# A change to a kernel

A Trainium2 kernel in raw Bass. Each change is traced through the code before it is run; then its result is given, and at the end why.

## The inputs

From the reference program:

~~~python
D_MODEL = 1024
BATCH = 1
SEQ = 256
DEPTH = 2
HEAD_DIM = 64
SCALE = HEAD_DIM ** -0.5
ROPE_THETA = 10000.0
NORM_EPS = 1e-5
BAND = 128
A_HEADS = 8
A_KV_HEADS = 2
A_GROUP = A_HEADS // A_KV_HEADS
CMP_BLOCK = 32
CMP_STRIDE = 16
CMP_HIDDEN = 256
SEL_BLOCK = 64
SEL_TOPK = 16
NSA_WINDOW = 512
NSA_QBLOCK = 64
N_BRANCH = 3
B_HEADS = 8
B_KV_HEADS = 2
B_GROUP = B_HEADS // B_KV_HEADS
B_WINDOW = 128
C_HEADS = 16
C_PATTERNS = ((128, 1), (512, 4), (2048, 16))
A_Q = A_HEADS * HEAD_DIM
A_KV = A_KV_HEADS * HEAD_DIM
A_GATES = A_HEADS * N_BRANCH
B_Q = B_HEADS * HEAD_DIM
B_KV = B_KV_HEADS * HEAD_DIM
EVEN_IN = A_Q + 6 * A_KV + A_GATES + B_Q + 2 * B_KV
EVEN_MIX = A_Q + B_Q
ODD_IN = 3 * C_HEADS * HEAD_DIM
ODD_MIX = C_HEADS * HEAD_DIM
FFN_HIDDEN = -(-8 * D_MODEL // (3 * 256)) * 256
N_EVEN = (DEPTH + 1) // 2
N_ODD = DEPTH // 2
D_HEAD = 64
GRID_W = 64
Q_BLOCK = 128
RMS_EPS = 1e-6
H_A = D_MODEL // (2 * D_HEAD)
WIN_R = 8
WIN_C = 16
H_B = D_MODEL // (2 * D_HEAD)
def setup_inputs(seed=0):
    out = dict(first_inputs(seed))
    for name, value in second_inputs(seed + 1).items():
        if name != "x":
            out[name + "_2"] = value
    return out
def setup_inputs(seed=0):
    import zlib
    import numpy as np
    out = dict(_drawn_inputs(seed))
    spreads = {}
    factors = {'attn_norm': 4.511,
     'final_norm': 2.747,
     'cmp_pe_k': 8.0,
     'cmp_pe_v': 7.512,
     'sinks': 6.771,
     'gq_a_2': 6.423,
     'gk_a_2': 6.609,
     'rpb_a_2': 3.394,
     'gq_b_2': 8.0,
     'gk_b_2': 8.0,
     'g_cq_2': 8.0,
     'g_ckv_2': 5.942,
     'gq_c_2': 8.0,
     'gk_c_2': 8.0,
     'gq_d_2': 13.576,
     'lam_q1_2': 36.768,
     'lam_k1_2': 64.0,
     'lam_q2_2': 2.699,
     'lam_k2_2': 37.957,
     'gk_d_2': 4.001,
     'g_sub_d_2': 8.0}
    for name, (base, spread) in spreads.items():
        noise = np.random.default_rng([zlib.crc32(name.encode()), seed]).standard_normal(out[name].shape)
        drawn = base * np.exp(spread * noise) if base else spread * noise
        out[name] = __import__('jax').numpy.asarray(drawn.astype(out[name].dtype))
    for name, factor in factors.items():
        out[name] = (out[name] * factor).astype(out[name].dtype)
    return out
~~~

## The kernel

This version passes the check below. Parts that the changes do not touch are left out, as marked.

~~~python
import numpy as np
import concourse.bass as bass
from concourse import mybir
from contextlib import ExitStack
F32 = mybir.dt.float32
F32R = mybir.dt.float32r
BF16 = mybir.dt.bfloat16
ALU = mybir.AluOpType
ACT = mybir.ActivationFunctionType
AX = mybir.AxisListType
P = 128
T = 256
NT = T // P
D = 1024
KT = D // P
HD = 64
SCALE = HD ** -0.5
FFN = 2816
FT = FFN // P
NEG = -1.0e30
EPS_1, EPS_2 = 1e-5, 1e-6
MLA_D = 96
LAM_INIT = 0.8 - 0.6 * float(np.exp(-0.3))
CMP = T // 16 - 1
UNIT = 1024
RING = 8
AHEAD = 4
def cut(lo, hi):
    return [(a, min(512, hi - a)) for a in range(lo, hi, 512)]
COLS = {
# ... lines 31 to 41 left out
    def chunk(name, c, tiles, width):
        per = max(k for k in (1, 2, 4, 8) if k * width <= UNIT and tiles % k == 0)
        for k in range(0, tiles, per):
            out.append((name, c, k, per, width))
    def projection(name, which=None):
# ... lines 47 to 71 left out
UNITS = stream()
FIRST, LAST = {}, {}
# ... lines 74 to 76 left out
DENSE, _d = {}, 0
# ... lines 78 to 80 left out
    DENSE[_name] = _d
    _d += _n
FILL, _f = {}, 0
# ... lines 84 to 86 left out
    FILL[_name] = _f
    _f += _n
NORM_HI = {"norm0": 0, "norm1": 4, "norm2": 8, "norm3": 12, "norm5": 16, "norm6": 20}
STAGES = ("attn0", "attn1", "attn2", "attn3")
# ... lines 91 to 96 stand in the diff
    TAB[_name] = (_c, _n)
# ... lines 98 to 106 left out
def net(nc, a, out):
    ctx = ExitStack()
    sems = {}
    def sem(name):
        if name not in sems:
            sems[name] = ctx.enter_context(nc.semaphore(name))
        return sems[name]
    BASE = 16896
    cursor = [BASE]
    def place(name, shape, dtype=F32, at=None):
        size = 2 if dtype == BF16 else 4
        for n in shape[1:]:
            size *= n
        where = cursor[0] if at is None else at
        t = nc.alloc_sbuf_tensor_at(name, shape, dtype, offset=where)
        if at is None:
            cursor[0] = where + (size + 31) // 32 * 32
        return t
    x = place("x", [P, NT, D])
    hT_hi = place("hT_hi", [P, KT, T], F32R)
    hT_lo = place("hT_lo", [P, KT, T], F32R)
# ... lines 128 to 134 left out
    gb = place("gb", [P, D])
# ... lines 136 to 138 left out
    small = place("small", [P, 736])
    w2 = place("w2", [P, 2, 192])
    pe_sb = place("pe_sb", [P, 2, 16])
    gsub = place("gsub", [P, 1])
# ... lines 143 to 148 left out
    hA = place("hA", [P, NT, D])
    tmp = place("tmp", [P, 1536])
    extra = place("extra", [P, 3584])
    reg = place("reg", [P, 24, T])
    prob_at = cursor[0]
# ... lines 154 to 156 left out
    hid_hi = place("hid_hi", [P, FT, T], F32R, at=phase_at)
# ... lines 158 to 165 stand in the diff
    TB, OB, SUM = 4, 6, 3
    tab = lambda n: table[:, TAB[n][0]:TAB[n][0] + TAB[n][1]]
    ident = tab("ident")
# ... lines 169 to 173 left out
    gain = lambda n: gains[:, GAIN[n][0]:GAIN[n][0] + GAIN[n][1]]
# ... lines 175 to 177 left out
    gT = z[:, 4608:6656].rearrange("p (k t) -> p k t", k=KT)
# ... lines 179 to 184 left out
    lo_q = extra[:, 0:1536].rearrange("p (t n) -> p t n", t=NT)
# ... lines 186 to 199 stand in the diff
    esink = small[:, 280:296].rearrange("p (h t) -> p h t", t=NT)
    lam = small[:, 296:300]
    cm, cden, cfac = small[:, 300:316], small[:, 316:332], small[:, 332:348]
    cexp = small[:, 352:592]
# ... lines 204 to 210 stand in the diff
    acc_free = [sem("acc_free_0"), sem("acc_free_1")]
    t_filled = sem("t_filled")
    t_drained = [sem("t_drained_even"), sem("t_drained_odd")]
    t_hi = sem("t_hi")
    scores_ready, max_ready, exp_ready = sem("scores_ready"), sem("max_ready"), sem("exp_ready")
    probs_ready, pv_done = sem("probs_ready"), sem("pv_done")
    mix_prod, mix_hi, mix_lo = sem("mix_prod"), sem("mix_hi"), sem("mix_lo")
    even_up, silu_ready, hid_ready = sem("even_up"), sem("silu_ready"), sem("hid_ready")
    hid32_ready, hid_hi_ready = sem("hid32_ready"), sem("hid_hi_ready")
    def unit_parts(n):
        name, c, k0, ks, w = UNITS[n]
# ... lines 222 to 237 left out
    def halves(n):
        _, _, _, ks, w = UNITS[n]
        return tuple(t[:, n % RING, 0:ks * w].rearrange("p (k n) -> p k n", k=ks) for t in (w_hi, w_lo))
# ... lines 241 to 257 left out
        w, buf, lo = {"qp": (P, z0, 0), "qr": (P, hA, 0), "bq": (P, z0, 1304), "q": (P, z1, 0), "k": (P, z1, 1024),
                      "qa": (P, z2, 0), "ka": (P, z2, 512), "qb": (P, z2, 1536), "qd": (P, z3, 416),
                      "kd": (P, z3, 928), "qc": (MLA_D, lo_q, 0), "kc": (MLA_D, hA, 0)}[kind]
        return buf[:, t, lo + i * w:lo + (i + 1) * w]
    def pair_row(stage, kind, h):
        lo = HD * (h % 2)
        return reg[lo:lo + HD, BLOCK[stage][kind, h // 2], :]
    def dup_row(stage, kind, h, like):
        lo = HD * (like % 2)
# ... lines 267 to 336 left out
    def norm_dst(stage):
        def f(buf, k):
            t, k4 = k // 2, 4 * (k % 2)
            return buf[:, k4:k4 + 4, t * P:(t + 1) * P]
        return f
# ... lines 342 to 356 stand in the diff
        chain = [0]
        def link(ins):
            chain[0] += 1
            ins.then_inc(sem("pool_chain"), 1)
            pool.wait_ge(sem("pool_chain"), chain[0])
# ... lines 362 to 371 stand in the diff
            src = z0[:, t, 512:768].rearrange("p (h d) -> p h d", d=HD)
# ... lines 373 to 383 stand in the diff
            for u in range(6):
                dr = u - 2 - half
                src = bass.AP(rp.tensor, rp.offset + (dr + 7) * 31 + 15 - 63, [[1, 64], [15 * 31, 8], [1, 64]])
                pool.dma_start(bias_na[64 * half:64 * half + 64, :, u, :], src).then_inc(sem("bias_in"), 16)
                n_bias += 16
        pool.wait_ge(sem("bias_in"), n_bias)
        for half in range(2):
# ... lines 391 to 398 left out
        pool.sem_inc(sem("bias_ready"), 1)
        power("qa", hrs[:, 0:16], hss[:, 0:16], 16)
# ... lines 401 to 415 stand in the diff
        split_to = [0]
        def split(upto):
            for u in range(split_to[0], min(upto, len(UNITS))):
                act.wait_ge(slot_full[u % RING], LANDED[u])
                if u >= RING:
                    act.wait_ge(units_used, u - RING + 1)
                size = UNITS[u][3] * UNITS[u][4]
                n.activation(w_hi[:, u % RING, 0:size], w_raw[:, u % RING, 0:size], ACT.Copy).then_inc(hi_ready, 1)
            split_to[0] = max(split_to[0], min(upto, len(UNITS)))
        def load_gain(k, wait, dst=None):
# ... lines 426 to 437 stand in the diff
                act.wait_ge(t_filled, f + 1)
                n.activation(norm_dst(stage)(hT_hi, k), ps[:, TB + f % 2, :].rearrange("p (b t) -> p b t", b=4),
                             ACT.Copy).then_inc(t_hi, 1)
# ... lines 441 to 448 left out
        def take(name, c, dst, dense=None, done=None):
# ... lines 450 to 453 left out
        def chunk(name, c, buf):
            done = LAST[name, c]
            split(done + AHEAD)
            take(name, c, (buf, *COLS[name][0][c]), done=done)
# ... lines 458 to 482 left out
        def attention(stage):
            inst, i0, f0 = INST[stage], INST0[stage], FILL[stage]
            base = next_units(stage)
            for s in range(len(inst) + LAG + 4):
# ... lines 487 to 501 left out
                if 0 <= j < len(inst) and (f0 + j) % 2 == 0:
# ... lines 503 to 507 left out
                    n.activation(probT[:, i % 2, 0:w], ps[:, TB, 0:w], ACT.Copy).then_inc(t_drained[0], 1)
                e = s - LAG - 3
                if e >= 0 and e < len(inst) and inst[e]["ends"]:
# ... lines 511 to 516 stand in the diff
                act.wait_ge(pv_done, INST0[stage] + e + 1)
# ... lines 518 to 532 left out
               .then_inc(sem("small_in"), 16)
# ... lines 534 to 540 stand in the diff
        n.activation(ident_r[:, :], ident, ACT.Copy)
        n.activation(mask_b[:, :, :], masks[:, 0:2, :], ACT.Copy)
        n.activation(logc[:, 0, :], masks[:, 2, :], ACT.Copy).then_inc(sem("narrow"), 1)
# ... lines 544 to 555 left out
        chunk("w_in_e", 4, z0)
# ... lines 557 to 574 stand in the diff
        attention("attn0")
        def projection_out(name):
# ... lines 577 to 587 stand in the diff
            chunk("w_qkv_o", c, z1)
            if 1 <= c < 5:
# ... lines 590 to 602 stand in the diff
            act.wait_ge(sem(name + "_in"), 1)
            n.activation(tmp_heads(src), src, ACT.Square).then_inc(sem(name + "_sq"), 1)
# ... lines 605 to 615 left out
        gate_chunks("w_in_e_2", (5, 6), DENSE["gate_e"])
# ... lines 617 to 623 stand in the diff
        squares("qd", heads(z3[:, :, 416:928]), 8)
        for k in range(2):
            f = FILL["lora"] + k
            act.wait_ge(t_filled, f + 1)
# ... lines 628 to 633 left out
        for c, (lo, w) in enumerate(cut(0, 768)):
# ... lines 635 to 638 left out
        for c, (lo, w) in enumerate(cut(0, 1024)):
# ... lines 640 to 647 left out
            act.wait_ge(sem(name + "_in"), 1)
# ... lines 649 to 654 left out
    def _(dve):
# ... lines 656 to 658 left out
        def link(ins):
            chain[0] += 1
            ins.then_inc(sem("dve_chain"), 1)
            dve.wait_ge(sem("dve_chain"), chain[0])
        def signal(ins, name, k=1):
            ins.then_inc(sem(name), 1)
            dve.wait_ge(sem(name), k)
        def split(upto):
            for u in range(split_to[0], min(upto, len(UNITS))):
                dve.wait_ge(hi_ready, u + 1)
                size = UNITS[u][3] * UNITS[u][4]
# ... lines 670 to 695 stand in the diff
                if f % 2:
                    dve.wait_ge(t_filled, f + 1)
# ... lines 698 to 703 left out
        def take(d, buf, lo, w, done):
            dve.wait_ge(units_used, done)
            v.tensor_copy(buf[:, 1, lo:lo + w], ps[:, 2 * (d % 2) + 1, 0:w]).then_inc(acc_free[1], 1)
        def chunk(name, c, buf):
            done = LAST[name, c]
# ... lines 709 to 725 stand in the diff
            sh = [P, NT, H, half]
# ... lines 727 to 747 left out
        def attention(stage, at_step=None):
# ... lines 749 to 805 left out
        def mix_low(stage, e):
# ... lines 807 to 818 left out
# ... lines 819 to 831 stand in the diff
        chunk("w_in_e", 1, z0)
        rotate(heads(z0[:, :, 768:896]), [kd[:, :, 4:6, 0, :], kd[:, :, 4:6, 1, :]], rope, 2, 32)
        dve.sem_inc(sem("ks_ready"), 1)
# ... lines 835 to 837 left out
        dve.sem_inc(sem("kw_ready"), 1)
        drain("prep0", range(4, 7))
# ... lines 840 to 846 stand in the diff
                    pr = slice(64 * l2, 64 * l2 + 64)
# ... lines 848 to 862 left out
        link(v.tensor_scalar(small[:, 200:248], small[:, 200:248], 1.0, None, ALU.add))
# ... lines 864 to 869 stand in the diff
# ... lines 870 to 883 left out
        link(v.tensor_reduce(out=cm, in_=ce, axis=AX.X, op=ALU.max))
# ... lines 885 to 887 left out
        link(v.tensor_reduce(out=cden, in_=ce, axis=AX.X, op=ALU.add))
# ... lines 889 to 897 left out
        f = FILL["cmp_p"]
# ... lines 899 to 915 stand in the diff
                sec = heads(z1[:, :, 512 * c:512 * c + 512])
                rotate(sec, [sec], rope_q if c < 2 else rope, 8, 32)
                dve.sem_inc(sem("qk1_ready"), 1)
# ... lines 919 to 933 stand in the diff
            sq = tmp_heads(src)
# ... lines 935 to 938 left out
        def head_scale(name, at, H, w, src, g=None):
            dve.wait_ge(sem(name + "_rstd"), 1)
# ... lines 941 to 997 left out
        dve.sem_inc(sem("kb_ready"), 1)
# ... lines 999 to 1007 stand in the diff
                link(v.tensor_tensor_reduce(out=tmp[:, 0:w], in0=z3[:, t, lo:lo + w], in1=z3[:, t, lo:lo + w],
                                            scale=1.0 / w, scalar=0.0, op0=ALU.mult, op1=ALU.add,
                                            accum_out=hss[:, 2 * t + k:2 * t + k + 1]))
        signal(v.tensor_scalar(hss[:, 0:4], hss[:, 0:4], EPS_2, None, ALU.add), "lora_ms")
        for k in range(2):
            link(v.tensor_tensor_reduce(out=tmp[:, 0:HD], in0=gain(f"lam_q{k + 1}_2"), in1=gain(f"lam_k{k + 1}_2"),
                                        scale=1.0, scalar=0.0, op0=ALU.mult, op1=ALU.add,
# ... lines 1015 to 1026 left out
        for k in range(2):
            f = FILL["lora"] + k
            dve.wait_ge(sem("lora_hi"), k + 1)
            v.tensor_tensor(lr_lo[:, 2 * k:2 * k + 2, :].rearrange("p b t -> p (b t)"), ps[:, TB + f % 2, :],
                            lr_hi[:, 2 * k:2 * k + 2, :].rearrange("p b t -> p (b t)").bitcast(F32), ALU.subtract)\
             .then_inc(t_drained[f % 2], 1)
# ... lines 1033 to 1038 stand in the diff
        chunk("w_in_o_2", 2, z3)
        head_stats("kd", 20, 8, HD, kd_)
        split(LAST["w_cq_b_2", 0] + AHEAD)
        for c, (lo, w) in enumerate(cut(0, 768)):
# ... lines 1043 to 1047 left out
        for c, (lo, w) in enumerate(cut(0, 1024)):
# ... lines 1049 to 1059 left out
        for name, src, at in (("qc", qh, 0), ("kc", kcat, 16)):
            dve.sem_inc(sem(name + "_in"), 1)
# ... lines 1062 to 1067 left out
        for src, ro, gn in ((qh, 0, "gq_c_2"), (kcat, 16, "gk_c_2")):
# ... lines 1069 to 1074 left out
            dve.sem_inc(sem("mla_ready"), 1)
        split(LAST["w_in_o_2", 5] + AHEAD)
# ... lines 1077 to 1106 stand in the diff
        def open_fill(f):
            if f >= 2:
                pe.wait_ge(t_drained[f % 2], f // 2)
        def drained(f):
            pe.wait_ge(t_drained[0], (f + 2) // 2)
            pe.wait_ge(t_drained[1], (f + 1) // 2)
        def transpose_blocks(stage, fills):
            for k in fills:
                f = FILL[stage] + k
                open_fill(f)
                for b, (kind, i) in enumerate(PREP[stage][2 * k:2 * k + 2]):
                    for t in range(NT):
                        src = source(kind, i, t)
                        ins = m.transpose(ps[0:src.shape[1], TB + f % 2, b * T + t * P:b * T + t * P + P], src, ident)
# ... lines 1121 to 1135 stand in the diff
            return m.matmul(o, lhs[0], rhs[1], start=False, stop=stop)
        def chunk(name, c, dense, lhs=(hT_hi, hT_lo), tiles=KT):
# ... lines 1138 to 1143 stand in the diff
                        pe.wait_ge(acc_free[t], dense - 1)
                    for k in range(ks):
                        kk = k0 + k
                        l = tuple(b[:, kk, t * P:(t + 1) * P] for b in lhs)
                        ins = product(ps[:, 2 * (dense % 2) + t, 0:w], l, (wh[:, k, :], wl[:, k, :]),
                                      kk == 0, kk == tiles - 1)
                ins.then_inc(units_used, 1)
# ... lines 1151 to 1179 left out
        def ffn(layer):
            for c in range(FT // 2):
                first, last = FIRST[f"gu{layer}", c], LAST[f"gu{layer}", c]
                pe.wait_ge(lo_ready, last)
                for j in (2 * c, 2 * c + 1):
# ... lines 1185 to 1187 left out
                    for gate in range(2):
                        for u in range(first, last):
                            wh, wl = halves(u)
# ... lines 1191 to 1196 stand in the diff
                            if gate and j % 2:
                                ins.then_inc(units_used, 1)
# ... lines 1199 to 1217 stand in the diff
                if s < len(inst):
# ... lines 1219 to 1264 left out
                if at_step:
# ... lines 1266 to 1272 stand in the diff
        pe.wait_ge(sem("q0_ready"), 1)
# ... lines 1274 to 1283 left out
        for t in range(NT):
            pe.wait_ge(acc_free[t], d + 5)
        for s, name in enumerate(("cmp_k_w1", "cmp_v_w1")):
# ... lines 1287 to 1301 stand in the diff
            ins = m.matmul(ps[:, KC, 0:2 * CMP], w2[:, f, 0:128], h1k[:, f, :], start=f == 0, stop=f == 1)
        ins.then_inc(sem("kc"), 1)
        pe.wait_ge(sem("h1v"), 1)
# ... lines 1305 to 1328 left out
        drained(f)
        pe.wait_ge(sem("vc_sb"), 1)
        pe.wait_ge(sem("narrow"), 1)
# ... lines 1332 to 1339 stand in the diff
        from_norm(2, "norm2")
# ... lines 1341 to 1404 left out
        for t in range(NT):
            pe.wait_ge(acc_free[t], DENSE["gate_o"] + 4)
# ... lines 1407 to 1415 stand in the diff
        project_out("w_out_o_2", 28)
    ctx.close()
def rotation(angles, signs, scale=1.0):
# ... lines 1419 to 1432 left out
    count = (i - j <= 128).astype(int) + ((i - j) % 4 == 0) + ((i - j) % 16 == 0)
# ... lines 1434 to 1463 left out
~~~

## The check

Each version is built for the chip and then run in the instruction-level simulator with its race detector on. The run must end, and the outputs must be finite and agree with the reference within bounds. A version can fail by a data race, a semaphore race, a deadlock, NaN or inf, wrong values, a read of memory that it has not written, or a refusal by the build. The simulator fills memory that was never written with NaN and refuses most reads of bytes that still belong to an earlier tile.

## Change 1, to the kernel above

~~~diff
--- before.py
+++ after.py
@@ -91,6 +91,7 @@
 INST0 = {"attn0": 0, "attn1": 24, "attn2": 40, "attn3": 56}
 PAIR0 = {"attn0": 0, "attn1": 8, "attn2": 16, "attn3": 24}
 LAG = 2
+TAIL = 4
 TAB, _c = {}, 0
 for _name, _n in [("ident", 128), ("masks", 1152), ("cmask", 32), ("rope", 256), ("rope_q", 256), ("rope_ax", 256),
                   ("rope_mla", 128), ("rope_part", 64)]:
@@ -158,8 +159,8 @@
     hid_lo = place("hid_lo", [P, FT, T], F32R, at=phase_at + 4 * FT * T)
     silu_g = place("silu_g", [P, 2, T], at=phase_at + 8 * FT * T)
     hid32 = place("hid32", [P, 2, T], at=phase_at + 8 * FT * T + 2048)
-    bt_hi = place("bt_hi", [P, 2, 16, 2 * CMP], F32R, at=prob_at)
-    bt_lo = place("bt_lo", [P, 2, 16, 2 * CMP], F32R, at=prob_at + 3840)
+    bt_hi = place("bt_hi", [P, 2, 16, 32], F32R, at=prob_at)
+    bt_lo = place("bt_lo", [P, 2, 16, 32], F32R, at=prob_at + 4096)
     lr_hi = place("lr_hi", [P, 4, T], F32R, at=prob_at)
     lr_lo = place("lr_lo", [P, 4, T], F32R, at=prob_at + 4096)
     ps = ctx.enter_context(nc.psum_tensor("ps", [P, 8, 512], F32))
@@ -186,14 +187,17 @@
     lo_kv = extra[:, 1536:3584].rearrange("p (t n) -> p t n", t=NT)
     kcat = hA[:, :, 0:768].rearrange("p t (h d) -> p t h d", d=MLA_D)
     h1v = hA[:, 0, 512:1024].rearrange("p (f u h c) -> p f u h c", f=2, u=2, h=4)
+    h1 = tmp[0:32, 1024:1536]
     vbd = hA[:, 1, 512:1024].rearrange("p (u n) -> p u n", u=2)
     od = z[:, 0:1024].rearrange("p (h t) -> p h t", h=4)
     ones = extra[:, 0:P]
     gain_final = prob[:, 0:2, :].rearrange("p b n -> p (b n)")
     tm = lambda h, w=HD: tmp[:, 0:NT * h * w].rearrange("p (t h d) -> p t h d", t=NT, h=h)
+    odp = z[:, 0:1024].rearrange("p (f n) -> p f n", f=2)
+    od_sq = tmp[:, 512:1536].rearrange("p (f n) -> p f n", f=2)
     tmp_heads = lambda ap: tm(ap.shape[2], ap.shape[3])
     bc = lambda ap, shape: ap.to_broadcast(shape)
-    ss, ms, rstd = small[:, 0:2], small[:, 2:4], small[:, 4:6]
+    ss, ms, rstd = small[:, 0:4], small[:, 4:6], small[:, 6:8]
     halfs = small[:, 8:72]
     hss, hrs = small[:, 72:136], small[:, 136:200]
     gates = small[:, 200:248].rearrange("p (t h b) -> p t h b", t=NT, h=8)
@@ -204,7 +208,7 @@
     nsink, ldot = small[:, 592:600], small[:, 600:602]
     h1k = small[:, 604:664].rearrange("p (f n) -> p f n", f=2)
     kcT = small[:, 664:694]
-    H1, KC, VC, CS = ((2, 3), (0, 1)), 6, 7, 0
+    H1, HT, KC, VC, CS = 2, 1, 6, 7, 0
     slot_full = [sem(f"slot_full_{s}") for s in range(RING)]
     hi_ready, lo_ready = sem("hi_ready"), sem("lo_ready")
     units_used = sem("units_used")
@@ -342,15 +346,19 @@
     block = ctx.enter_context(nc.Block())
     @block.sync
     def _(sp):
-        sp.dma_start(x[:, :, :], a["x"][0].rearrange("(t p) n -> p t n", p=P)).then_inc(sem("x_in"), 16)
+        for t in range(NT):
+            sp.dma_start(x[:, t, :], a["x"][0, t * P:(t + 1) * P, :]).then_inc(sem(f"x{t}_in"), 16)
         for n in range(len(UNITS)):
             if n >= RING:
                 sp.wait_ge(units_used, n - RING + 1)
             for dst, src in unit_parts(n):
                 sp.dma_start(dst, src).then_inc(slot_full[n % RING], 16)
-        sp.wait_ge(sem("x_final"), 1)
-        sp.dma_start(out[0].rearrange("(t p) n -> p t n", p=P), x[:, :, :]).then_inc(sem("stored"), 16)
-        sp.wait_ge(sem("stored"), 16)
+        for c in range(2):
+            for t in range(NT):
+                sp.wait_ge(acc_free[t], DENSE["w_out_o_2"] + c + 1)
+                cols = slice(c * 512, c * 512 + 512)
+                sp.dma_start(out[0, t * P:(t + 1) * P, cols], x[:, t, cols]).then_inc(sem("stored"), 16)
+        sp.wait_ge(sem("stored"), 64)
     @block.gpsimd
     def _(pool):
         g = nc.gpsimd
@@ -362,10 +370,15 @@
         def power(name, o, i, n):
             pool.wait_ge(sem(name + "_ms"), 1)
             g.tensor_tensor(o, i, halfs[:, 0:n], ALU.pow).then_inc(sem(name + "_rstd"), 1)
+        def norm_power(k):
+            for t in range(NT):
+                pool.wait_ge(sem(f"norm{k}_ms"), t + 1)
+                g.tensor_tensor(rstd[:, t:t + 1], ms[:, t:t + 1], halfs[:, 0:1], ALU.pow)\
+                 .then_inc(sem(f"norm{k}_rstd"), 1)
         link(g.memset(halfs, -0.5))
-        power("norm0", rstd, ms, 2)
+        norm_power(0)
         g.memset(extra[:, 2560:3072], 0.0).then_inc(sem("zeros"), 1)
-        pool.wait_ge(sem("norm0_used"), 1)
+        pool.wait_ge(t_filled, FILL["norm0"] + 4)
         g.memset(hA[:, :, 512:1024], 0.0).then_inc(sem("zeros"), 1)
         for t in range(NT):
             pool.wait_ge(acc_free[t], DENSE["w_in_e"] + 2)
@@ -373,11 +386,14 @@
             for c in range(2):
                 ins = g.tensor_copy(kd[:, t, 0:4, c, :], src)
         ins.then_inc(sem("cmp_dup"), 1)
-        power("norm1", rstd, ms, 2)
-        power("norm2", rstd, ms, 2)
-        power("norm3", rstd, ms, 2)
-        power("norm4", rstd, ms, 2)
-        power("norm5", rstd, ms, 2)
+        norm_power(1)
+        norm_power(2)
+        norm_power(3)
+        for t in range(NT):
+            for k in (4, 5):
+                pool.wait_ge(sem(f"norm{k}_ms"), t + 1)
+                g.tensor_tensor(rstd[:, t:t + 1], ms[:, t:t + 1], halfs[:, 0:1], ALU.pow)\
+                 .then_inc(sem(f"norm{k}_rstd"), 1)
         rp = a["rpb_a_2"]
         n_bias = 0
         for half in range(2):
@@ -401,15 +417,23 @@
         power("ka", hrs[:, 16:32], hss[:, 16:32], 16)
         power("qb", hrs[:, 32:48], hss[:, 32:48], 16)
         power("kb", hrs[:, 48:52], hss[:, 48:52], 4)
-        power("norm6", rstd, ms, 2)
+        norm_power(6)
         power("lora", hrs[:, 0:4], hss[:, 0:4], 4)
         power("qd", hrs[:, 4:20], hss[:, 4:20], 16)
         power("kd", hrs[:, 20:36], hss[:, 20:36], 16)
         power("mla", hrs[:, 0:32], hss[:, 0:32], 32)
+        pool.wait_ge(sem("gsub_ready"), 1)
+        for t in range(NT):
+            pool.wait_ge(acc_free[t], DENSE["gate_o"] + 4)
+        gd = gT[:, 4:8, :].rearrange("p (f h) t -> p f (h t)", f=2)
+        link(g.tensor_scalar(gd, gd, gsub[:, 0:1], None, ALU.mult))
         for hf in range(2):
-            pool.wait_ge(sem("od_ms"), hf + 1)
-            g.tensor_tensor(tmp[:, 1024:1536], tmp[:, 1024:1536], bc(halfs[:, 0:1], [P, 512]), ALU.pow)\
-             .then_inc(sem("od_rstd"), 1)
+            pool.wait_ge(mix_hi, PAIR0["attn3"] + 2 * hf + 2)
+            if hf == 0:
+                link(g.memset(ones, 1.0))
+            link(g.tensor_tensor(od_sq[:, hf, :], odp[:, hf, :], odp[:, hf, :], ALU.mult))
+            pool.sem_inc(sem("od_sq"), 1)
+        g.tensor_tensor(odp, odp, gd, ALU.mult).then_inc(sem("od_gated"), 1)
     @block.scalar
     def _(act):
         n = nc.scalar
@@ -426,12 +450,22 @@
             name, r = NORM_G[k]
             src = a[name][r:r + 1, :] if name != "final_norm" else a[name].rearrange("(o n) -> o n", o=1)
             if wait is not None:
-                act.wait_ge(sem(f"norm{wait}_h"), 2)
+                act.wait_ge(sem(f"norm{wait}_h"), 4)
             act.dma_start(gb[:, :] if dst is None else dst, src.partition_broadcast(P))\
                .then_inc(sem(f"gain{k}_in"), 16)
-        def square_sum(k):
-            act.wait_ge(sem(f"norm{k}_x"), 1)
-            n.activation(hA[:, 0, :], x[:, 0, :], ACT.Square, accum_out=ss[:, 0:1]).then_inc(sem(f"norm{k}_ss"), 1)
+        def square(k, t, c, ready, count):
+            act.wait_ge(ready, count)
+            cols = slice(c * 512, c * 512 + 512)
+            n.activation(hA[:, t, cols], x[:, t, cols], ACT.Square, scale=D ** -0.5,
+                         accum_out=ss[:, 2 * t + c:2 * t + c + 1]).then_inc(sem(f"norm{k}_ss"), 1)
+        def squares_out(name, k):
+            for c in range(2):
+                for t in range(NT):
+                    square(k, t, c, acc_free[t], DENSE[name] + c + 1)
+        def squares_down(layer, k):
+            for t in range(NT):
+                for c in range(2):
+                    square(k, t, c, acc_free[t], DENSE[f"down{layer}"] + c + 1)
         def norm_high(stage):
             for k in range(4):
                 f = FILL[stage] + k
@@ -511,6 +545,14 @@
                     mix_high(stage, e)
                 if s >= 3 and s % 2:
                     split(base + min(RING, (s - 1) // 2))
+                if stage == "attn3" and s == 16:
+                    act.wait_ge(sem("od_ms"), 2)
+                    n.activation(tmp[:, 512:1536], tmp[:, 512:1536], ACT.Sqrt).then_inc(sem("od_rms"), 1)
+                if stage == "attn3" and s in (18, 19):
+                    hf = s - 18
+                    act.wait_ge(sem("od_normed"), hf + 1)
+                    n.activation(hT_hi[:, 4 + 2 * hf:6 + 2 * hf, :].rearrange("p h t -> p (h t)"), odp[:, hf, :],
+                                 ACT.Copy).then_inc(sem("od_hi"), 1)
         def mix_high(stage, e):
             p = inst_pair(stage, e)
             if stage in ("attn0", "attn1"):
@@ -534,7 +576,9 @@
         act.dma_start(pe_sb[:, 0, :], a["cmp_pe_k"]).then_inc(sem("small_in"), 16)
         act.dma_start(pe_sb[:, 1, :], a["cmp_pe_v"]).then_inc(sem("small_in"), 16)
         act.dma_start(gsub[:, :], a["g_sub_d_2"].rearrange("o n -> n o")).then_inc(sem("small_in"), 16)
-        square_sum(0)
+        for t in range(NT):
+            for c in range(2):
+                square(0, t, c, sem(f"x{t}_in"), 16)
         split(4)
         act.wait_ge(sem("table_in"), 16)
         n.activation(ident_b[:, :], ident, ACT.Copy)
@@ -557,18 +601,11 @@
         done = LAST["cmp_k_w1", 0]
         split(done + AHEAD)
         act.wait_ge(units_used, done)
-        for f in range(2):
-            ins = n.activation(h1k[:, f, :], ps[:, H1[0][f], 0:2 * CMP], ACT.Silu)
-        ins.then_inc(sem("h1k"), 1)
+        n.activation(h1[:, 0:256], ps[0:32, H1, 0:256], ACT.Silu).then_inc(sem("h1"), 1)
         done = LAST["cmp_v_w1", 0]
         split(done + AHEAD)
         act.wait_ge(units_used, done)
-        act.wait_ge(sem("zeros"), 2)
-        for f in range(2):
-            for u in range(2):
-                ins = n.activation(h1v[:, f, u, :, 0:CMP],
-                                   bc(ps[:, H1[1][f], CMP * u:CMP * u + CMP].unsqueeze(1), [P, 4, CMP]), ACT.Silu)
-        ins.then_inc(sem("h1v"), 1)
+        n.activation(h1[:, 256:512], ps[0:32, H1 + 1, 0:256], ACT.Silu).then_inc(sem("h1"), 1)
         drain("prep0", range(8, 11))
         act.wait_ge(sem("cmp_shift"), 1)
         n.activation(cexp, cexp, ACT.Exp).then_inc(sem("cmp_exp"), 1)
@@ -577,11 +614,11 @@
             for c in range(2):
                 split(LAST[name, c] + AHEAD)
         projection_out("w_out_e")
-        square_sum(1)
+        squares_out("w_out_e", 1)
         norm_high("norm1")
         load_gain(2, 1)
         ffn(0)
-        square_sum(2)
+        squares_down(0, 2)
         norm_high("norm2")
         load_gain(3, 2)
         for c in range(6):
@@ -590,13 +627,16 @@
                 drain("prep1", range(2 * c - 2, 2 * c))
         attention("attn1")
         projection_out("w_out_o")
-        square_sum(3)
+        squares_out("w_out_o", 3)
         norm_high("norm3")
         load_gain(5, 3)
         load_gain(4, 3, dst=gain_final)
         ffn(1)
-        square_sum(4)
-        square_sum(5)
+        for t in range(NT):
+            for c in range(2):
+                square(4, t, c, acc_free[t], DENSE["down1"] + c + 1)
+            for c in range(2):
+                square(5, t, c, sem("norm4_h"), 2 * t + c + 1)
         norm_high("norm5")
         load_gain(6, 5)
         def squares(name, src, count):
@@ -617,7 +657,7 @@
         drain("prep2", range(4, 7))
         attention("attn2")
         projection_out("w_out_e_2")
-        square_sum(6)
+        squares_out("w_out_e_2", 6)
         norm_high("norm6")
         chunk("w_in_o_2", 0, z3)
         chunk("w_in_o_2", 1, z3)
@@ -670,26 +710,38 @@
                 v.tensor_tensor(w_lo[:, u % RING, 0:size], w_raw[:, u % RING, 0:size],
                                 w_hi[:, u % RING, 0:size].bitcast(F32), ALU.subtract).then_inc(lo_ready, 1)
             split_to[0] = max(split_to[0], min(upto, len(UNITS)))
-        def norm(k, eps, transposed=True, g=None):
-            link(v.tensor_tensor_reduce(out=hA[:, 1, :], in0=x[:, 1, :], in1=x[:, 1, :], scale=1.0, scalar=0.0,
-                                        op0=ALU.mult, op1=ALU.add, accum_out=ss[:, 1:2]))
-            dve.wait_ge(sem(f"norm{k}_ss"), 1)
-            signal(v.tensor_scalar(ms, ss, 1.0 / D, eps, ALU.mult, ALU.add), f"norm{k}_ms")
-            dve.wait_ge(sem(f"norm{k}_rstd"), 1)
-            dve.wait_ge(sem(f"gain{k}_in"), 16)
-            for t in range(NT):
-                dst = hA[:, t, :] if transposed else x[:, t, :]
-                v.scalar_tensor_tensor(out=dst, in0=x[:, t, :], scalar=rstd[:, t:t + 1],
-                                       in1=gb[:, :] if g is None else g, op0=ALU.mult, op1=ALU.mult)\
-                 .then_inc(sem(f"norm{k}_h"), 1)
-            dve.wait_ge(sem(f"norm{k}_h"), 2)
-        def norm_low(stage):
-            for k in range(4):
-                f = FILL[stage] + k
-                dve.wait_ge(t_hi, NORM_HI[stage] + k + 1)
-                dst = norm_dst(stage)
-                v.tensor_tensor(dst(hT_lo, k), ps[:, TB + f % 2, :].rearrange("p (b t) -> p b t", b=4),
-                                dst(hT_hi, k).bitcast(F32), ALU.subtract).then_inc(t_drained[f % 2], 1)
+        def stats(k, t, eps, pieces):
+            dve.wait_ge(sem(f"norm{k}_ss"), pieces)
+            v.scalar_tensor_tensor(out=ms[:, t:t + 1], in0=ss[:, 2 * t:2 * t + 1], scalar=eps,
+                                   in1=ss[:, 2 * t + 1:2 * t + 2], op0=ALU.add, op1=ALU.add)\
+             .then_inc(sem(f"norm{k}_ms"), 1)
+        def scale(k, t, q, dst=None, g=None):
+            dve.wait_ge(sem(f"norm{k}_rstd"), t + 1)
+            if t == 0 and q == 0:
+                dve.wait_ge(sem(f"gain{k}_in"), 16)
+            cols = slice(q * 512, q * 512 + 512)
+            v.scalar_tensor_tensor(out=(hA if dst is None else dst)[:, t, cols], in0=x[:, t, cols],
+                                   scalar=rstd[:, t:t + 1], in1=(gb if g is None else g)[:, cols],
+                                   op0=ALU.mult, op1=ALU.mult).then_inc(sem(f"norm{k}_h"), 1)
+        def low(stage, k):
+            f = FILL[stage] + k
+            dve.wait_ge(t_hi, NORM_HI[stage] + k + 1)
+            dst = norm_dst(stage)
+            v.tensor_tensor(dst(hT_lo, k), ps[:, TB + f % 2, :].rearrange("p (b t) -> p b t", b=4),
+                            dst(hT_hi, k).bitcast(F32), ALU.subtract).then_inc(t_drained[f % 2], 1)
+        def norm_first(k, eps, pieces):
+            stats(k, 0, eps, pieces)
+            scale(k, 0, 0)
+            scale(k, 0, 1)
+        def norm_second(k, eps):
+            stage = f"norm{k}"
+            stats(k, 1, eps, 4)
+            low(stage, 0)
+            scale(k, 1, 0)
+            low(stage, 1)
+            scale(k, 1, 1)
+            low(stage, 2)
+            low(stage, 3)
         def drain(stage, fills):
             for k in fills:
                 f = FILL[stage] + k
@@ -709,17 +761,22 @@
             split(done + AHEAD)
             take(DENSE[name] + c, buf, *COLS[name][0][c], done)
             wait_taken(name, c + 1)
-        def add_residual(name, k, done):
-            for t in range(NT):
-                for c in range(2):
-                    d = DENSE[name] + c
-                    if t == 0:
-                        dve.wait_ge(units_used, done[c])
-                    v.tensor_tensor(x[:, t, c * 512:c * 512 + 512], x[:, t, c * 512:c * 512 + 512],
-                                    ps[:, 2 * (d % 2) + t, :], ALU.add).then_inc(acc_free[t], 1)
-                dve.wait_ge(acc_free[t], DENSE[name] + 2)
-                if t == 0 and k is not None:
-                    dve.sem_inc(sem(f"norm{k}_x"), 1)
+        def add(name, t, c):
+            d = DENSE[name] + c
+            cols = slice(c * 512, c * 512 + 512)
+            v.tensor_tensor(x[:, t, cols], x[:, t, cols], ps[:, 2 * (d % 2) + t, :], ALU.add)\
+             .then_inc(acc_free[t], 1)
+        def added(name, t):
+            dve.wait_ge(acc_free[t], DENSE[name] + 2)
+        def add_down(layer, t):
+            name = f"down{layer}"
+            if t == 0:
+                dve.wait_ge(sem("down_first"), layer + 1)
+            else:
+                dve.wait_ge(units_used, LAST[name, FT - 1])
+            add(name, t, 0)
+            add(name, t, 1)
+            added(name, t)
         def rotate(src, dst_list, rt_, H, half):
             t_ = tm(H, 2 * half)
             cos, sin = rt_[:, :, 0, :], rt_[:, :, 1, :]
@@ -819,13 +876,11 @@
             dve.wait_ge(mix_hi, p + 1)
             k = mix_tile(stage, p)
             v.tensor_tensor(hT_lo[:, k, :], src, hT_hi[:, k, :].bitcast(F32), ALU.subtract).then_inc(mix_lo, 1)
-        dve.wait_ge(sem("x_in"), 16)
-        dve.sem_inc(sem("norm0_x"), 1)
-        norm(0, EPS_1)
+        norm_first(0, EPS_1, 2)
+        norm_second(0, EPS_1)
         split(4)
         dve.wait_ge(sem("narrow"), 1)
         link(v.tensor_tensor(logc[:, 1, :], masks[:, 2, :], logc[:, 0, :].bitcast(F32), ALU.subtract))
-        norm_low("norm0")
         chunk("w_in_e", 0, z0)
         rotate(heads(z0[:, :, 0:512]), [heads(hA[:, :, 0:512])], rope_q, 8, 32)
         dve.sem_inc(sem("q0_ready"), 1)
@@ -840,7 +895,8 @@
         dve.wait_ge(t_drained[0], (FILL["prep0"] + 6 + 1) // 2)
         dve.wait_ge(t_drained[1], (FILL["prep0"] + 6) // 2)
         dve.wait_ge(sem("small_in"), 96)
-        bt32 = tmp[:, 0:960].rearrange("p (s l n) -> p s l n", s=2, l=16)
+        bt32 = tmp[:, 0:1024].rearrange("p (s l n) -> p s l n", s=2, l=16)
+        link(v.memset(tmp[:, 0:1024], 0.0))
         for s in range(2):
             for u in range(2):
                 for l2 in range(2):
@@ -864,6 +920,16 @@
         link(v.reciprocal(small[:, 200:248], small[:, 200:248]))
         split(LAST["cmp_v_w1", 0])
         drain("prep0", range(8, 11))
+        dve.wait_ge(sem("h1_T"), 1)
+        dve.wait_ge(sem("zeros"), 2)
+        for f in range(2):
+            ins = v.tensor_copy(h1k[:, f, :], ps[:, HT, 32 * f:32 * f + 2 * CMP])
+        ins.then_inc(sem("h1k"), 1)
+        for f in range(2):
+            for u in range(2):
+                lo = 64 + 32 * f + CMP * u
+                ins = v.tensor_copy(h1v[:, f, u, :, 0:CMP], bc(ps[:, HT, lo:lo + CMP].unsqueeze(1), [P, 4, CMP]))
+        ins.then_inc(sem("h1v"), 1)
         dve.wait_ge(sem("kc"), 1)
         v.tensor_scalar(kcT, ps[:, KC, 0:2 * CMP], SCALE, None, ALU.mult).then_inc(sem("kc_sb"), 1)
         dve.wait_ge(sem("vc"), 1)
@@ -899,17 +965,27 @@
         dve.wait_ge(t_filled, f + 1)
         v.tensor_copy(pcT.rearrange("p u q -> p (u q)"), ps[:, TB + f % 2, :]).then_inc(t_drained[f % 2], 1)
         attention("attn0")
-        def projection_out(name, k):
-            split(LAST[name, 0] + AHEAD)
+        def projection_out(name, index, k, eps):
             split(LAST[name, 1] + AHEAD)
-            add_residual(name, k, [LAST[name, c] for c in range(2)])
-        projection_out("w_out_e", 1)
-        norm(1, EPS_1)
-        norm_low("norm1")
+            dve.wait_ge(units_used, LAST[name, 0])
+            for t in range(NT):
+                add(name, t, 0)
+            dve.wait_ge(sem("out_first"), index)
+            add(name, 0, 1)
+            if k is not None:
+                added(name, 0)
+                norm_first(k, eps, 3)
+            dve.wait_ge(units_used, LAST[name, 1])
+            add(name, 1, 1)
+            if k is not None:
+                added(name, 1)
+                norm_second(k, eps)
+        projection_out("w_out_e", 1, 1, EPS_1)
         ffn(0)
-        add_residual("down0", 2, [LAST["down0", FT - 1]] * 2)
-        norm(2, EPS_1)
-        norm_low("norm2")
+        add_down(0, 0)
+        norm_first(2, EPS_1, 2)
+        add_down(0, 1)
+        norm_second(2, EPS_1)
         for c in range(6):
             chunk("w_qkv_o", c, z1)
             if c < 4:
@@ -919,15 +995,18 @@
             if 1 <= c < 5:
                 drain("prep1", range(2 * c - 2, 2 * c))
         attention("attn1")
-        projection_out("w_out_o", 3)
-        norm(3, EPS_1)
-        norm_low("norm3")
+        projection_out("w_out_o", 2, 3, EPS_1)
         ffn(1)
-        add_residual("down1", 4, [LAST["down1", FT - 1]] * 2)
-        norm(4, EPS_1, transposed=False, g=gain_final)
-        dve.sem_inc(sem("norm5_x"), 1)
-        norm(5, EPS_2)
-        norm_low("norm5")
+        for t in range(NT):
+            add_down(1, t)
+            stats(4, t, EPS_1, 2 * t + 2)
+            scale(4, t, 0, dst=x, g=gain_final)
+            scale(4, t, 1, dst=x, g=gain_final)
+            if t == 0:
+                dve.wait_ge(sem("norm4_h"), 2)
+                norm_first(5, EPS_2, 2)
+        dve.wait_ge(sem("norm4_h"), 4)
+        norm_second(5, EPS_2)
         def head_stats(name, at, H, w, src):
             dve.sem_inc(sem(name + "_in"), 1)
             dve.wait_ge(sem(name + "_sq"), 1)
@@ -999,9 +1078,7 @@
         split(LAST["w_in_e_2", 6] + AHEAD)
         drain("prep2", range(4, 7))
         attention("attn2")
-        projection_out("w_out_e_2", 6)
-        norm(6, EPS_2)
-        norm_low("norm6")
+        projection_out("w_out_e_2", 3, 6, EPS_2)
         chunk("w_in_o_2", 0, z3)
         for t in range(NT):
             for k, (lo, w) in enumerate(((0, 256), (256, 128))):
@@ -1033,6 +1110,7 @@
         link(v.tensor_scalar(gain("gq_c_2"), gain("gq_c_2"), float(MLA_D) ** -0.5, None, ALU.mult))
         link(v.tensor_scalar(gain("gq_d_2"), gain("gq_d_2"), SCALE, None, ALU.mult))
         link(v.tensor_scalar(gsub[:, :], gsub[:, :], 1.0 - LAM_INIT, None, ALU.mult))
+        dve.sem_inc(sem("gsub_ready"), 1)
         head_scale("qd", 4, 8, HD, qd_, gain("gq_d_2"))
         rotate(qd_[:, :, :, 0:16], [qd_[:, :, :, 0:16]], rope_part, 8, 8)
         dve.sem_inc(sem("qd_ready"), 1)
@@ -1077,30 +1155,22 @@
         drain("prep3", range(4, 12))
         def sub_norm(s):
             for hf in range(2):
-                if s == 14 + 2 * hf:
+                if s == 12 + 3 * hf:
+                    dve.wait_ge(sem("od_sum"), hf + 1)
+                    v.tensor_scalar(od_sq[:, hf, :], ps[:, SUM, :], 1.0 / P, EPS_2, ALU.mult, ALU.add)\
+                     .then_inc(sem("od_ms"), 1)
+                if s == 17 + hf:
+                    dve.wait_ge(sem("od_rms"), 1)
+                    link(v.reciprocal(od_sq[:, hf, :], od_sq[:, hf, :]))
                     if hf == 0:
-                        dve.wait_ge(mix_hi, PAIR0["attn3"] + 4)
-                        link(v.memset(ones, 1.0))
-                    o_ = od[:, 2 * hf:2 * hf + 2, :]
-                    sq = tmp[:, 512:1024].rearrange("p (h t) -> p h t", h=2)
-                    signal(v.tensor_tensor(sq, o_, o_, ALU.mult), "od_sq", hf + 1)
-                if s == 15 + 2 * hf:
-                    dve.wait_ge(sem("od_sum"), hf + 1)
-                    var = tmp[:, 1024:1536]
-                    signal(v.tensor_scalar(var, ps[:, SUM, :], 1.0 / P, EPS_2, ALU.mult, ALU.add), "od_ms", hf + 1)
-                    dve.wait_ge(sem("od_rstd"), hf + 1)
-                    o_ = od[:, 2 * hf:2 * hf + 2, :].rearrange("p h t -> p (h t)")
-                    g_ = gT[:, 4 + 2 * hf:6 + 2 * hf, :].rearrange("p h t -> p (h t)")
-                    link(v.tensor_tensor(var, var, o_, ALU.mult))
-                    link(v.scalar_tensor_tensor(out=o_, in0=var, scalar=gsub[:, 0:1], in1=g_, op0=ALU.mult,
-                                                op1=ALU.mult))
-                    hi_ = hT_hi[:, 4 + 2 * hf:6 + 2 * hf, :].rearrange("p h t -> p (h t)")
-                    lo_ = hT_lo[:, 4 + 2 * hf:6 + 2 * hf, :].rearrange("p h t -> p (h t)")
-                    link(v.tensor_copy(hi_, o_))
-                    signal(v.tensor_tensor(lo_, o_, hi_.bitcast(F32), ALU.subtract), "od_done", hf + 1)
+                        dve.wait_ge(sem("od_gated"), 1)
+                    signal(v.tensor_tensor(odp[:, hf, :], odp[:, hf, :], od_sq[:, hf, :], ALU.mult), "od_normed", hf + 1)
+                if s == 19 + hf:
+                    dve.wait_ge(sem("od_hi"), hf + 1)
+                    hi_, lo_ = (b[:, 4 + 2 * hf:6 + 2 * hf, :].rearrange("p h t -> p (h t)") for b in (hT_hi, hT_lo))
+                    v.tensor_tensor(lo_, odp[:, hf, :], hi_.bitcast(F32), ALU.subtract).then_inc(sem("od_done"), 1)
         attention("attn3", sub_norm)
-        projection_out("w_out_o_2", None)
-        dve.sem_inc(sem("x_final"), 1)
+        projection_out("w_out_o_2", 4, None, None)
     @block.tensor
     def _(pe):
         m = nc.tensor
@@ -1121,15 +1191,21 @@
                 ins.then_inc(t_filled, 1)
         def from_norm(k, stage):
             for t in range(NT):
-                pe.wait_ge(sem(f"norm{k}_h"), t + 1)
                 for q in range(2):
+                    pe.wait_ge(sem(f"norm{k}_h"), 2 * t + q + 1)
                     f = FILL[stage] + 2 * t + q
                     open_fill(f)
                     for b in range(4):
                         kt = 4 * q + b
                         ins = m.transpose(ps[:, TB + f % 2, b * P:b * P + P], hA[:, t, kt * P:(kt + 1) * P], ident)
                     ins.then_inc(t_filled, 1)
-            drained(FILL[stage] + 3)
+            drained(FILL[stage] + 2)
+            late[0] = FILL[stage] + 3
+        late = [None]
+        def tile_ready(kk):
+            if kk >= 4 and late[0] is not None:
+                drained(late[0])
+                late[0] = None
         def product(o, lhs, rhs, start, stop):
             m.matmul(o, lhs[1], rhs[0], start=start, stop=False)
             m.matmul(o, lhs[0], rhs[0], start=False, stop=False)
@@ -1138,6 +1214,7 @@
             for u in range(FIRST[name, c], LAST[name, c]):
                 pe.wait_ge(lo_ready, u + 1)
                 _, _, k0, ks, w = UNITS[u]
+                tile_ready(k0 + ks - 1)
                 wh, wl = halves(u)
                 for t in range(NT):
                     if k0 == 0 and dense >= 2:
@@ -1191,6 +1268,7 @@
                             lo = 256 * gate + P * (j % 2)
                             for k in range(2):
                                 kk = UNITS[u][2] + k
+                                tile_ready(kk)
                                 ins = product(ps[:, g % 4, T * gate:T * gate + T],
                                               (wh[:, k, lo:lo + P], wl[:, k, lo:lo + P]),
                                               (hT_hi[:, kk, :], hT_lo[:, kk, :]), kk == 0, kk == KT - 1)
@@ -1199,19 +1277,26 @@
                     if j % 2 == 0:
                         ins.then_inc(even_up, 1)
             d = DENSE[f"down{layer}"]
-            for j in range(FT):
+            def down(j, t):
                 u = FIRST[f"down{layer}", j]
                 pe.wait_ge(lo_ready, u + 1)
-                if j == 0:
-                    pe.wait_ge(hid_ready, (layer + 1) * FT)
                 wh, wl = halves(u)
                 for half in range(2):
-                    for t in range(NT):
-                        cols = slice(half * 512, half * 512 + 512)
-                        l = tuple(b[:, j, t * P:(t + 1) * P] for b in (hid_hi, hid_lo))
-                        ins = product(ps[:, 2 * ((d + half) % 2) + t, :], l, (wh[:, 0, cols], wl[:, 0, cols]),
-                                      j == 0, j == FT - 1)
+                    cols = slice(half * 512, half * 512 + 512)
+                    l = tuple(b[:, j, t * P:(t + 1) * P] for b in (hid_hi, hid_lo))
+                    ins = product(ps[:, 2 * ((d + half) % 2) + t, :], l, (wh[:, 0, cols], wl[:, 0, cols]),
+                                  j == 0, j == FT - 1)
+                return ins
+            pe.wait_ge(hid_ready, (layer + 1) * FT)
+            for j in range(FT - TAIL):
+                for t in range(NT):
+                    ins = down(j, t)
                 ins.then_inc(units_used, 1)
+            for j in range(FT - TAIL, FT):
+                ins = down(j, 0)
+            ins.then_inc(sem("down_first"), 1)
+            for j in range(FT - TAIL, FT):
+                down(j, 1).then_inc(units_used, 1)
         def attention(stage, at_step=None):
             inst, i0, f0 = INST[stage], INST0[stage], FILL[stage]
             for s in range(len(inst) + LAG + 1):
@@ -1266,7 +1351,6 @@
                     at_step(s)
         pe.wait_ge(sem("table_in"), 16)
         from_norm(0, "norm0")
-        pe.sem_inc(sem("norm0_used"), 1)
         d = DENSE["w_in_e"]
         chunk("w_in_e", 0, d)
         chunk("w_in_e", 1, d + 1)
@@ -1287,15 +1371,19 @@
             for u in range(FIRST[name, 0], LAST[name, 0]):
                 pe.wait_ge(lo_ready, u + 1)
                 wh, wl = halves(u)
-                for f in range(2):
-                    for k in range(4):
-                        l = UNITS[u][2] + k
-                        cols = slice(f * P, f * P + P)
-                        ins = product(ps[:, H1[s][f], 0:2 * CMP], (wh[:, k, cols], wl[:, k, cols]),
-                                      (bt_hi[:, s, l, :], bt_lo[:, s, l, :]), l == 0, l == 15)
+                for k in range(4):
+                    l = UNITS[u][2] + k
+                    ins = product(ps[0:32, H1 + s, 0:256], (bt_hi[:, s, l, :], bt_lo[:, s, l, :]),
+                                  (wh[:, k, :], wl[:, k, :]), l == 0, l == 15)
                 ins.then_inc(units_used, 1)
         pe.wait_ge(sem("b_ready"), 1)
         transpose_blocks("prep0", range(8, 11))
+        pe.wait_ge(sem("h1"), 2)
+        for s in range(2):
+            for f in range(2):
+                lo = 32 * (2 * s + f)
+                ins = m.transpose(ps[:, HT, lo:lo + 32], h1[:, 256 * s + P * f:256 * s + P * f + P], ident[0:32, 0:32])
+        ins.then_inc(sem("h1_T"), 1)
         pe.wait_ge(sem("h1k"), 1)
         pe.wait_ge(sem("small_in"), 96)
         for f in range(2):
@@ -1332,8 +1420,21 @@
         attention("attn0")
         def project_out(name, pairs):
             pe.wait_ge(mix_lo, pairs)
-            for c in range(2):
-                chunk(name, c, DENSE[name] + c)
+            chunk(name, 0, DENSE[name])
+            d = DENSE[name] + 1
+            for t in range(NT):
+                pe.wait_ge(acc_free[t], d - 1)
+                for u in range(FIRST[name, 1], LAST[name, 1]):
+                    pe.wait_ge(lo_ready, u + 1)
+                    wh, wl = halves(u)
+                    for k in range(2):
+                        kk = UNITS[u][2] + k
+                        l = tuple(b[:, kk, t * P:(t + 1) * P] for b in (hT_hi, hT_lo))
+                        ins = product(ps[:, 2 * (d % 2) + t, :], l, (wh[:, k, :], wl[:, k, :]), kk == 0, kk == KT - 1)
+                    if t:
+                        ins.then_inc(units_used, 1)
+                if t == 0:
+                    ins.then_inc(sem("out_first"), 1)
         project_out("w_out_e", 8)
         from_norm(1, "norm1")
         ffn(0)
@@ -1407,9 +1508,11 @@
         drained(FILL["prep3"] + 11)
         def sub_norm(s):
             for hf in range(2):
-                if s == 14 + 2 * hf:
+                if s == 11 + 3 * hf:
                     pe.wait_ge(sem("od_sq"), hf + 1)
-                    m.matmul(ps[:, SUM, :], ones[:, :], tmp[:, 512:1024], start=True, stop=True)\
+                    if hf:
+                        pe.wait_ge(sem("od_ms"), 1)
+                    m.matmul(ps[:, SUM, :], ones[:, :], od_sq[:, hf, :], start=True, stop=True)\
                      .then_inc(sem("od_sum"), 1)
         attention("attn3", sub_norm)
         pe.wait_ge(sem("od_done"), 2)
~~~

### Trace

**Step 1. Hunks in order.**
- Constants: `TAIL = 4`. `bt_hi`/`bt_lo` padded from 30 to 32 columns, `bt_lo` at +4096. `h1` is `tmp[0:32, 1024:1536]`. `odp`, `od_sq` are views of `z` and `tmp`. `ss` is four columns, `ms` 4:6, `rstd` 6:8. `H1, HT` are banks 2/3 and 1.
- sync: `x` loads as two DMAs (`x0_in`, `x1_in`) and stores as four, on `acc_free`.
- gpsimd: `norm_power` per row tile; the second zeros memset waits on `t_filled`; the sub-norm's squares and gate product move here.
- scalar: all squares, in half-row pieces; one Silu per compression branch; Sqrt and the `hT_hi` copy for the sub-norm.
- vector: `stats`, `scale`, `low`, split residual adds, `h1k`/`h1v` copies, new `sub_norm`.
- tensor: late drain of fill 3, swapped compression operands plus four transposes, second output chunk and down tail split by `t`.

**Step 2. Norm statistics.** `scale=D ** -0.5` makes each piece sum(x²)/1024; `stats` computes ss0 + eps + ss1, the mean plus eps. `small` columns 0:4, 4:6, 6:8 end where `halfs` begins at 8. Norm 0 has pieces (t0,c0),(t0,c1),(t1,c0),(t1,c1); waits of 2 and 4 match. After `squares_out` the order is (c0,t0),(c0,t1),(c1,t0),(c1,t1); tile 0 is complete at 3, which `norm_first(k, eps, 3)` asks for. `squares_down` is t-outer, so 2 and 4. The counts agree.

**Step 3. Can ACT's junk squares in `hA` hit a reader?** For `w_out_e`, `square(1,0,0)` waits `acc_free[0]` at DENSE+1. That add follows `units_used` of chunk 0, after PE's `mix_lo` wait, so attention's reads of `hA` are over. `scale` overwrites a tile only after its `rstd`, hence after its `ss` pieces. Ordered.

**Step 4. Norms 4 and 5 share `ss`, `ms`, `rstd`.** ACT runs (4,0,0),(4,0,1),(5,0,0),(5,0,1),(4,1,·),(5,1,·). `square(5,0,0)` waits `norm4_h` 1; `scale(4,0,0)` needed `norm4_rstd`, so `stats(4,0)` had already read `ss`. DVE waits `norm4_h` 2 before `norm_first(5)`, so `rstd[:,0]` has been read before Pool rewrites it at `norm5_ms` 1. Pool alternates 4,5 for t=0 and then t=1, the order in which DVE signals. `add_down(1,1)` follows `norm_first(5)`, and ACT's (4,1,0) waits for it; nothing ahead of it on DVE needs that ACT instruction. In-place `x` is read by norm 5 only after the `norm4_h` waits of 2 and 4. No cycle or stale value.

**Step 5. Transposes and late drain.** Fill 0 needs `norm_h` 1, fill 1 needs 2, fill 2 needs 3 and the drain of fill 0, fill 3 needs 4 and the drain of fill 1. DVE issues low 0, scale (1,0), low 1, scale (1,1), low 2, low 3: each fill finds its input. `drained(FILL+2)` covers both halves of t=0 and tiles 0–3 of t=1. Fill 3 writes tiles 4–7 of t=1; `tile_ready` blocks any `kk >= 4` until it drains, in both `chunk` and `ffn`. `norm_high` cannot overwrite `hT` under the preceding projection: its `t_filled` comes from PE transposes behind those matmuls, and the Trainium skill states matmuls complete in program order.

**Step 6. Ring with late `units_used`.** Output chunk 1 is four units of two tiles, and t=0 uses all four without releasing one. DVE's `split(LAST+AHEAD)` ends at unit LAST+3, needing `units_used` ≥ LAST−4: chunk 0 exactly. The down tail withholds the last four units; 18 are released, again LAST−4. Even a split four ahead does not deadlock, and RING=8 holds 4+4.

**Step 7. PSUM in the split passes.** After `out_first`, DVE reads bank 2·(d%2) while PE writes bank 2·(d%2)+1. After `down_first`, DVE reads banks 0 and 2 while PE writes 1 and 3. No shared bank. PE's `acc_free[t] >= d-1` frees the bank used by dense d−2.

**Step 8. Compression.** `bt32` is 2·16·32=1024 floats, zeroed with `link`; so the two padding columns are not NaN. `bt_hi` takes 4096 bytes, ending where `bt_lo` starts. The conversion lines are left out. The product gives [32,256] in banks 2 and 3: bt is [128,32] stationary, weights [128,256] moving. Silu goes to disjoint halves of `h1`. Transposes take [32,128] to [128,32] with `ident[0:32,0:32]`, at columns 0, 32, 64, 96 of bank 1; PE waited `acc_free` d+5 before these banks. DVE reads 30 columns at 0 and 32 for k, and at 64+32f+15u for v: matching. It waits `h1_T` and `zeros` 2 first. ACT's Silus depend only on splits and `units_used`, and precede its drain of fills 8–10, so PE's `h1` wait is met.

**Step 9. Sub-norm cycle.** Pool squares pair hf at `mix_hi` PAIR0+2 and +4. PE s=11 sums into bank 3; DVE s=12 reads it and signals `od_ms` 1; PE s=14 waits that before reusing bank 3; DVE s=15 gives `od_ms` 2; ACT s=16 takes Sqrt; DVE s=17, 18 take reciprocals and multiply; ACT s=18, 19 copy; DVE s=19, 20 subtract. Every wait points to an earlier step. Pool gates `odp` after both squares, and DVE waits `od_gated`. Algebra: o·gate·gsub/sqrt(mean+eps), as before. DVE's loop limit is left out; step 20 must exist in it. ACT's range is len+6, enough for 19 if attn3 has 16 instances, like the 16 before it.

**Step 10. Earlier Pool writes.** `ones` (`extra[:,0:128]`) is now filled after two pairs rather than four, and `tmp[:,512:1536]` is used earlier. Attention's own use of those bytes is left out, as is the gate writer behind `acc_free` gate_o+4. No printed line shows a conflict. `gsub` is scaled with `link` before `gsub_ready`. Pool touches only SBUF here.

**Step 11. Stores.** Each quarter waits its `acc_free[t]` at DENSE+c+1, incremented by the add of that quarter; four stores give 64, the final wait.

**Step 12. Weighing.** No printed line yields a fault. The riskiest new access is Pool's early writing of `tmp[:,512:1536]` and `ones`, held by `pool.wait_ge(mix_hi, PAIR0["attn3"] + 2 * hf + 2)`; after it comes DVE reaching s=20, else a deadlock. The forecast is a pass, with a residual chance of a race there.

Verdict before the run: it passes the check (chance of passing: 71 in 100).

### Result

The version passed the check.

## Why change 1 passed

A near version failed with a data race:

~~~text
RaceCondition: Single-core race (core 0)
WRITE(hA_71) without proper synchronization with prior op READ(hA_71) which is PE instruction #13, but this WRITE is only synchronized with PE instructions through #12.
Prior Instruction I-4918 :  PE Matmult wait:S[t_drained_odd]>=1 out=[dt.float32@ps_set+2560:[[4096, 128], [1, 128]]] in=[dt.float32@table_55_set:[[2272, 128], [1, 128]], dt.float32@hA_71_set+1536:[[2048, 128], [1, 128]]] start_tensor_calc=True stop_tensor_calc=True is_transpose=True tile_size=(128, 128) tile_position=(0, 0) 
[cut]
~~~

From that version to this one:

~~~diff
--- before.py
+++ after.py
@@ -379,5 +379,5 @@
         norm_power(0)
         g.memset(extra[:, 2560:3072], 0.0).then_inc(sem("zeros"), 1)
-        pool.wait_ge(sem("norm0_used"), 1)
+        pool.wait_ge(t_filled, FILL["norm0"] + 4)
         g.memset(hA[:, :, 512:1024], 0.0).then_inc(sem("zeros"), 1)
         for t in range(NT):
@@ -428,7 +428,8 @@
         gd = gT[:, 4:8, :].rearrange("p (f h) t -> p f (h t)", f=2)
         link(g.tensor_scalar(gd, gd, gsub[:, 0:1], None, ALU.mult))
-        link(g.memset(ones, 1.0))
         for hf in range(2):
             pool.wait_ge(mix_hi, PAIR0["attn3"] + 2 * hf + 2)
+            if hf == 0:
+                link(g.memset(ones, 1.0))
             link(g.tensor_tensor(od_sq[:, hf, :], odp[:, hf, :], odp[:, hf, :], ALU.mult))
             pool.sem_inc(sem("od_sq"), 1)
@@ -1351,5 +1352,4 @@
         pe.wait_ge(sem("table_in"), 16)
         from_norm(0, "norm0")
-        pe.sem_inc(sem("norm0_used"), 1)
         d = DENSE["w_in_e"]
         chunk("w_in_e", 0, d)
~~~

The easiest break is Pool's `g.memset(hA[:, :, 512:1024], 0.0)`, which overwrites normalised rows that PE still transposes. Fill 3 of `from_norm(0, "norm0")` reads `hA[:, 1, 512:1024]`.

In the kernel before the change, `norm0_used` was raised after `drained(FILL[stage] + 3)`, so DVE's read of fill 3 had already proved those transposes complete. The change stops at `drained(FILL[stage] + 2)`. The near version kept `pe.sem_inc(sem("norm0_used"), 1)` behind that weaker wait, where it proves only fills 0 to 2.

The message fits. Input offset 1536 is tile 1, column 512; output 2560 is bank 5; `t_drained_odd>=1` is `open_fill` for fill 3. At four transposes a fill, fill 3 starts at the 13th, and the write was synchronised only through #12. The printed part does not name the writer; Pool's memset covers those bytes, and its wait is the one the repair changes.

The passing version waits `pool.wait_ge(t_filled, FILL["norm0"] + 4)`. The fourth increment rides on fill 3's last transpose. The repair's other move, of `link(g.memset(ones, 1.0))`, writes `extra` and not `hA`, so it has no part in this message. The deciding rule is on the Trainium skill's PSUM page: an increment attached to the matmul fires at completion, one on a trailing nop does not (nor did the `sem_inc` here, behind a wait that covered only fills 0 to 2), and matmuls complete in program order.

On a chip. No chip run of this version is shown, and a pass in the simulator leaves that open.

The trace in hindsight. The forecast was right, but the place that nearly failed was not traced. Step 1 notes that "the second zeros memset waits on `t_filled`". Step 5 follows the shortened drain only into `hT`, and step 8 uses `zeros` only as DVE's wait; none asks whether PE had finished reading `hA`. Step 12 ranks another access as riskiest. One sentence of step 4 is false as written: norm 5 reads `x` "only after the `norm4_h` waits of 2 and 4" holds for DVE's `scale`, but ACT's `square(5, t, c, sem("norm4_h"), 2 * t + c + 1)` reads each half after counts 1, 2, 3 and 4. Each count covers the half that is read, so the step's conclusion stands. Steps 8, 9 and 10 leaned on left-out lines: the `bt` conversion, DVE's loop limit, attention's use of `tmp` and the gate writer. The pass settles those doubts for the simulator's run only.

To carry over. When a drain inside a helper is shortened, list every semaphore raised after it and every later overwrite of the buffers it protected; here the overwrite needs a signal that covers the last reading transpose, such as a semaphore carried by it.
